# Retiming the second half of the decay-gate computation at the start of the chunk pipeline and changing its PSUM bank

A Trainium2 kernel in Tile, reviewed for correctness before it was run.

## The reference

~~~python
import math
import jax
import jax.numpy as jnp
from jax import lax
import numpy as np
D_MODEL = 1024
BATCH = 1
SEQ = 1024
DEPTH = 1
N_MIXERS = 2
EPS = 1e-6
GDN_QK_HEADS = 8
GDN_V_HEADS = 16
GDN_HEAD_DIM = 128
GDN_CONV = 4
GDN_CHUNK = 64
GDN_QK_W = GDN_QK_HEADS * GDN_HEAD_DIM
GDN_V_W = GDN_V_HEADS * GDN_HEAD_DIM
GDN_CONV_W = 2 * GDN_QK_W + GDN_V_W
GDN_IN = GDN_CONV_W + GDN_V_W + 2 * GDN_V_HEADS
NSA_HEADS = 16
NSA_GROUPS = 4
NSA_HPG = NSA_HEADS // NSA_GROUPS
NSA_HEAD_DIM = 64
NSA_CMP_LEN = 32
NSA_CMP_STRIDE = 16
NSA_SLC_LEN = 64
NSA_TOP_K = 8
NSA_WINDOW = 512
NSA_QBLOCK = 128
NSA_Q_W = NSA_HEADS * NSA_HEAD_DIM
NSA_KV_W = NSA_GROUPS * NSA_HEAD_DIM
NSA_IN = 2 * NSA_Q_W + 6 * NSA_KV_W + 3 * NSA_HEADS
REL_BUCKETS = 32
REL_MAX_DIST = 128
NEG_INF = -1e30
kernel_name = 'hybrid_gdn_nsa_adaln'
def rms_norm(x, g):
    xf = x.astype(jnp.float32)
    y = xf * lax.rsqrt(jnp.mean(xf * xf, axis=-1, keepdims=True) + EPS)
    return (y * g.astype(jnp.float32)).astype(x.dtype)
def l2norm(x):
    return x * lax.rsqrt(jnp.sum(x * x, axis=-1, keepdims=True) + EPS)
def rel_bucket(dist):
    n = jnp.maximum(dist, 0)
    max_exact = REL_BUCKETS // 2
    nf = jnp.maximum(n, 1).astype(jnp.float32)
    large = max_exact + (jnp.log(nf / max_exact) / math.log(REL_MAX_DIST / max_exact)
                         * (REL_BUCKETS - max_exact)).astype(jnp.int32)
    large = jnp.minimum(large, REL_BUCKETS - 1)
    return jnp.where(n < max_exact, n, large)
def head_bias(rel_bias, dist):
    b = rel_bias[rel_bucket(dist)]
    return jnp.transpose(b, (2, 0, 1)).reshape(NSA_GROUPS, NSA_HPG, dist.shape[0], dist.shape[1])
def causal_depthwise_conv(x, w):
    kw, ch = w.shape
    return lax.conv_general_dilated(x, w[:, None, :].astype(x.dtype), window_strides=(1,),
                                    padding=[(kw - 1, 0)], dimension_numbers=('NWC', 'WIO', 'NWC'),
                                    feature_group_count=ch)
def gated_deltanet(h, w_in, conv_w, a_log, dt_bias, norm_w, w_out):
    bsz, t, _ = h.shape
    nh, dh, cs = GDN_V_HEADS, GDN_HEAD_DIM, GDN_CHUNK
    nc = t // cs
    f32 = jnp.float32
    proj = h @ w_in
    qkv, z, b_lin, a_lin = jnp.split(proj, [GDN_CONV_W, GDN_CONV_W + GDN_V_W, GDN_CONV_W + GDN_V_W + nh], axis=-1)
    qkv = jax.nn.silu(causal_depthwise_conv(qkv, conv_w)).astype(f32)
    q, k, v = jnp.split(qkv, [GDN_QK_W, 2 * GDN_QK_W], axis=-1)
    rep = nh // GDN_QK_HEADS
    q = jnp.repeat(l2norm(q.reshape(bsz, t, GDN_QK_HEADS, dh)), rep, axis=2) * (dh ** -0.5)
    k = jnp.repeat(l2norm(k.reshape(bsz, t, GDN_QK_HEADS, dh)), rep, axis=2)
    v = v.reshape(bsz, t, nh, dh)
    beta = jax.nn.sigmoid(b_lin.astype(f32))
    g = -jnp.exp(a_log.astype(f32)) * jax.nn.softplus(a_lin.astype(f32) + dt_bias.astype(f32))
    to_chunks = lambda u: u.reshape(bsz, nc, cs, nh, -1).transpose(0, 3, 1, 2, 4)
    q, k, v = to_chunks(q), to_chunks(k), to_chunks(v)
    beta = to_chunks(beta)[..., 0]
    gc = jnp.cumsum(to_chunks(g)[..., 0], axis=-1)
    idx = jnp.arange(cs)
    lower = idx[:, None] >= idx[None, :]
    strict = idx[:, None] > idx[None, :]
    decay = jnp.exp(jnp.where(lower, gc[..., :, None] - gc[..., None, :], -jnp.inf))
    kb = k * beta[..., None]
    a_mat = jnp.where(strict, jnp.einsum('bhncd,bhnsd->bhncs', kb, k) * decay, 0.0)
    eye = jnp.eye(cs, dtype=f32)
    l_mat = a_mat + eye
    t_mat = lax.linalg.triangular_solve(l_mat, jnp.broadcast_to(eye, l_mat.shape), left_side=True,
                                        lower=True, unit_diagonal=True)
    u = jnp.einsum('bhncs,bhnsd->bhncd', t_mat, v * beta[..., None])
    w = jnp.einsum('bhncs,bhnsd->bhncd', t_mat, kb * jnp.exp(gc)[..., None])
    qk = jnp.where(lower, jnp.einsum('bhncd,bhnsd->bhncs', q, k) * decay, 0.0)
    g_last = gc[..., -1]
    k_dec = k * jnp.exp(g_last[..., None] - gc)[..., None]
    q_dec = q * jnp.exp(gc)[..., None]
    xs = tuple(jnp.moveaxis(a, 2, 0) for a in (q_dec, qk, u, w, k_dec, jnp.exp(g_last)))
    def step(state, inp):
        qd, qkc, uc, wc, kd, gl = inp
        v_new = uc - jnp.einsum('bhcd,bhde->bhce', wc, state)
        o = jnp.einsum('bhcd,bhde->bhce', qd, state) + jnp.einsum('bhcs,bhse->bhce', qkc, v_new)
        state = state * gl[..., None, None] + jnp.einsum('bhcd,bhce->bhde', kd, v_new)
        return state, o
    s0 = jnp.zeros((bsz, nh, dh, dh), f32)
    _, o = lax.scan(step, s0, xs)
    o = o.transpose(1, 0, 3, 2, 4).reshape(bsz, t, nh, dh)
    o = rms_norm(o, norm_w) * jax.nn.silu(z.reshape(bsz, t, nh, dh).astype(f32))
    return o.reshape(bsz, t, nh * dh).astype(h.dtype) @ w_out
def native_sparse_attention(h, w_in, cmp_pos, cmp_w1, cmp_w2, rel_bias, w_out):
    bsz, t, _ = h.shape
    nh, ng, hpg, dh = NSA_HEADS, NSA_GROUPS, NSA_HPG, NSA_HEAD_DIM
    f32 = jnp.float32
    proj = h @ w_in
    q = proj[..., :NSA_Q_W].reshape(bsz, t, ng, hpg, dh).transpose(0, 2, 3, 1, 4) * (dh ** -0.5)
    kv = proj[..., NSA_Q_W:NSA_Q_W + 6 * NSA_KV_W].reshape(bsz, t, 6, ng, dh)
    kc, vc, ks, vs, kw, vw = [kv[:, :, i] for i in range(6)]
    off = NSA_Q_W + 6 * NSA_KV_W
    gates = jax.nn.sigmoid(proj[..., off:off + 3 * nh].astype(f32)).reshape(bsz, t, ng, hpg, 3)
    gates = gates.transpose(0, 2, 3, 1, 4)
    z = proj[..., off + 3 * nh:]
    n_cmp = (t - NSA_CMP_LEN) // NSA_CMP_STRIDE + 1
    tok = jnp.arange(n_cmp)[:, None] * NSA_CMP_STRIDE + jnp.arange(NSA_CMP_LEN)[None, :]
    def compress(xk, i):
        blk = xk[:, tok] + cmp_pos[i][None, None, :, None, :]
        blk = blk.transpose(0, 1, 3, 2, 4).reshape(bsz, n_cmp, ng, NSA_CMP_LEN * dh)
        return (jax.nn.silu(blk @ cmp_w1[i]) @ cmp_w2[i]).transpose(0, 2, 1, 3)
    k_cmp = compress(kc, 0)
    v_cmp = compress(vc, 1)
    cmp_end = jnp.arange(n_cmp) * NSA_CMP_STRIDE + NSA_CMP_LEN - 1
    n_slc = t // NSA_SLC_LEN
    k_sel = min(NSA_TOP_K, n_slc)
    c_start = jnp.arange(n_cmp)[:, None] * NSA_CMP_STRIDE
    s_start = jnp.arange(n_slc)[None, :] * NSA_SLC_LEN
    overlap = (jnp.clip(jnp.minimum(c_start + NSA_CMP_LEN, s_start + NSA_SLC_LEN) - jnp.maximum(c_start, s_start), 0)
               .astype(f32) / NSA_CMP_LEN)
    ks_blk = ks.reshape(bsz, n_slc, NSA_SLC_LEN, ng, dh).transpose(0, 3, 1, 2, 4)
    vs_blk = vs.reshape(bsz, n_slc, NSA_SLC_LEN, ng, dh).transpose(0, 3, 1, 2, 4)
    gather = jax.vmap(jax.vmap(lambda kb, ix: kb[ix]))
    tbl = rel_bias.T.reshape(ng, hpg, REL_BUCKETS)
    gi = jnp.arange(ng)[None, :, None, None, None]
    hi = jnp.arange(hpg)[None, None, :, None, None]
    blk_id = jnp.arange(n_slc)
    pad = ((0, 0), (0, 0), (NSA_WINDOW, 0), (0, 0))
    kw_p = jnp.pad(kw.transpose(0, 2, 1, 3), pad)
    vw_p = jnp.pad(vw.transpose(0, 2, 1, 3), pad)
    def query_block(bi):
        q0 = bi * NSA_QBLOCK
        qb = lax.dynamic_slice_in_dim(q, q0, NSA_QBLOCK, axis=3)
        gb = lax.dynamic_slice_in_dim(gates, q0, NSA_QBLOCK, axis=3)
        tq = q0 + jnp.arange(NSA_QBLOCK)
        dist = tq[:, None] - cmp_end[None, :]
        valid = dist >= 0
        s = jnp.einsum('bghqd,bgkd->bghqk', qb, k_cmp).astype(f32) + head_bias(rel_bias, dist)
        s = jnp.where(valid, s, NEG_INF)
        p_cmp = jax.nn.softmax(s, axis=-1) * jnp.any(valid, axis=-1)[:, None].astype(f32)
        o_cmp = jnp.einsum('bghqk,bgkd->bghqd', p_cmp.astype(v_cmp.dtype), v_cmp)
        imp = jnp.einsum('bghqk,ks->bgqs', p_cmp, overlap)
        cur = tq // NSA_SLC_LEN
        forced = (blk_id[None, :] == 0) | (blk_id[None, :] == cur[:, None]) | (blk_id[None, :] == cur[:, None] - 1)
        causal_blk = blk_id[None, :] * NSA_SLC_LEN <= tq[:, None]
        imp = jnp.where(forced, jnp.inf, jnp.where(causal_blk, imp, -jnp.inf))
        _, sel = lax.top_k(imp, k_sel)
        n_s = k_sel * NSA_SLC_LEN
        k_g = gather(ks_blk, sel).reshape(bsz, ng, NSA_QBLOCK, n_s, dh)
        v_g = gather(vs_blk, sel).reshape(bsz, ng, NSA_QBLOCK, n_s, dh)
        pos = (sel[..., None] * NSA_SLC_LEN + jnp.arange(NSA_SLC_LEN)).reshape(bsz, ng, NSA_QBLOCK, n_s)
        dist_s = tq[None, None, :, None] - pos
        s = jnp.einsum('bghqd,bgqsd->bghqs', qb, k_g).astype(f32) + tbl[gi, hi, rel_bucket(dist_s)[:, :, None]]
        s = jnp.where((dist_s >= 0)[:, :, None], s, NEG_INF)
        o_slc = jnp.einsum('bghqs,bgqsd->bghqd', jax.nn.softmax(s, axis=-1).astype(v_g.dtype), v_g)
        kwb = lax.dynamic_slice_in_dim(kw_p, q0, NSA_WINDOW + NSA_QBLOCK, axis=2)
        vwb = lax.dynamic_slice_in_dim(vw_p, q0, NSA_WINDOW + NSA_QBLOCK, axis=2)
        tk = q0 - NSA_WINDOW + jnp.arange(NSA_WINDOW + NSA_QBLOCK)
        dist_w = tq[:, None] - tk[None, :]
        valid_w = (dist_w >= 0) & (dist_w < NSA_WINDOW) & (tk[None, :] >= 0)
        s = jnp.einsum('bghqd,bgkd->bghqk', qb, kwb).astype(f32) + head_bias(rel_bias, dist_w)
        s = jnp.where(valid_w, s, NEG_INF)
        o_win = jnp.einsum('bghqk,bgkd->bghqd', jax.nn.softmax(s, axis=-1).astype(vwb.dtype), vwb)
        return (gb[..., 0:1] * o_cmp.astype(f32) + gb[..., 1:2] * o_slc.astype(f32)
                + gb[..., 2:3] * o_win.astype(f32))
    outs = lax.map(query_block, jnp.arange(t // NSA_QBLOCK))
    o = outs.transpose(1, 0, 4, 2, 3, 5).reshape(bsz, t, nh * dh)
    o = o * jax.nn.silu(z.astype(f32))
    return o.astype(h.dtype) @ w_out
def setup_inputs(seed: int = 0) -> dict:
    key = jax.random.key(seed)
    ks = jax.random.split(key, 20)
    n_a = (DEPTH + N_MIXERS - 1) // N_MIXERS
    n_b = DEPTH // N_MIXERS
    nrm = lambda k, shape, scale: jax.random.normal(k, shape, jnp.float32) * scale
    dt = jnp.exp(jax.random.uniform(ks[7], (n_a, GDN_V_HEADS), jnp.float32, math.log(1e-3), math.log(1e-1)))
    return {
        'x': nrm(ks[0], (BATCH, SEQ, D_MODEL), 1.0),
        'c': nrm(ks[1], (BATCH, D_MODEL), 1.0),
        'ada_w': nrm(ks[2], (DEPTH, D_MODEL, 3 * D_MODEL), D_MODEL ** -0.5),
        'ada_b': nrm(ks[3], (DEPTH, 3 * D_MODEL), 0.01),
        'norm_g': 1.0 + nrm(ks[4], (DEPTH, D_MODEL), 0.05),
        'gdn_w_in': nrm(ks[5], (n_a, D_MODEL, GDN_IN), D_MODEL ** -0.5),
        'gdn_conv_w': nrm(ks[6], (n_a, GDN_CONV, GDN_CONV_W), GDN_CONV ** -0.5),
        'gdn_a_log': jnp.log(jax.random.uniform(ks[8], (n_a, GDN_V_HEADS), jnp.float32, 1.0, 16.0)),
        'gdn_dt_bias': dt + jnp.log(-jnp.expm1(-dt)),
        'gdn_norm_w': 1.0 + nrm(ks[9], (n_a, GDN_HEAD_DIM), 0.05),
        'gdn_w_out': nrm(ks[10], (n_a, GDN_V_W, D_MODEL), GDN_V_W ** -0.5),
        'nsa_w_in': nrm(ks[11], (n_b, D_MODEL, NSA_IN), D_MODEL ** -0.5),
        'nsa_cmp_pos': nrm(ks[12], (n_b, 2, NSA_CMP_LEN, NSA_HEAD_DIM), 0.1),
        'nsa_cmp_w1': nrm(ks[13], (n_b, 2, NSA_CMP_LEN * NSA_HEAD_DIM, NSA_HEAD_DIM), (NSA_CMP_LEN * NSA_HEAD_DIM) ** -0.5),
        'nsa_cmp_w2': nrm(ks[14], (n_b, 2, NSA_HEAD_DIM, NSA_HEAD_DIM), NSA_HEAD_DIM ** -0.5),
        'nsa_w_out': nrm(ks[15], (n_b, NSA_Q_W, D_MODEL), NSA_Q_W ** -0.5),
        'rel_bias': nrm(ks[16], (REL_BUCKETS, NSA_HEADS), 0.5),
        'final_g': 1.0 + nrm(ks[17], (D_MODEL,), 0.05),
    }
def reference(x, c, ada_w, ada_b, norm_g, gdn_w_in, gdn_conv_w, gdn_a_log, gdn_dt_bias, gdn_norm_w, gdn_w_out,
              nsa_w_in, nsa_cmp_pos, nsa_cmp_w1, nsa_cmp_w2, nsa_w_out, rel_bias, final_g):
    cond = jax.nn.silu(c)
    for i in range(DEPTH):
        mod = cond @ ada_w[i] + ada_b[i]
        shift, scale, gate = jnp.split(mod, 3, axis=-1)
        hdn = rms_norm(x, norm_g[i]) * (1.0 + scale[:, None, :]) + shift[:, None, :]
        j = i // N_MIXERS
        if i % N_MIXERS == 0:
            y = gated_deltanet(hdn, gdn_w_in[j], gdn_conv_w[j], gdn_a_log[j], gdn_dt_bias[j], gdn_norm_w[j], gdn_w_out[j])
        else:
            y = native_sparse_attention(hdn, nsa_w_in[j], nsa_cmp_pos[j], nsa_cmp_w1[j], nsa_cmp_w2[j], rel_bias, nsa_w_out[j])
        x = x + gate[:, None, :] * y
    return rms_norm(x, final_g)
_drawn_inputs = setup_inputs
def setup_inputs(seed=0):
    import zlib
    import numpy as np
    out = dict(_drawn_inputs(seed))
    spreads = {}
    factors = {'ada_b': 5.087}
    for name, (base, spread) in spreads.items():
        noise = np.random.default_rng([zlib.crc32(name.encode()), seed]).standard_normal(out[name].shape)
        drawn = base * np.exp(spread * noise) if base else spread * noise
        out[name] = jnp.asarray(drawn.astype(out[name].dtype))
    for name, factor in factors.items():
        out[name] = (out[name] * factor).astype(out[name].dtype)
    return out
~~~

## The kernel before

This version passed the check below.

Parts that the change does not touch are left out, as marked.

~~~python
import itertools
from contextlib import ExitStack
import concourse.bass as bass
import concourse.tile as tile
from concourse import mybir
from concourse._compat import with_exitstack
from concourse.masks import make_identity
F32 = mybir.dt.float32
F32R = mybir.dt.float32r
BF16 = mybir.dt.bfloat16
AF = mybir.ActivationFunctionType
ALU = mybir.AluOpType
PSUM = bass.MemoryType.PSUM
DRAM = bass.MemoryType.DRAM
P = 128
EPS = 1e-6
NEG = -1e30
XB, WB = 8, 3
WA0 = 7
EV_ACT = (0, 1, 3, 5)
KV = (0, 0, 6, 6, 6, 6, 6, 7)
WARM = 14
PRE = (3, 5)
ND, ND0 = 3, 2
ZQ = (3, 2, 2, 2, 2, 2, 2, 1, 0)
RG = 1
LEV1 = (0, 7)
LAG, ZB, WGB = 3, 3, 1
EARLY, NLAST = 4, 3
NE = 15
TURN = 40
MM = 216
START, START1 = 8000, 65000
D_G, D_RG = 6000, 11000
D_N, D_A0, D_A = 3000, 1500, 1000
D_L0, D_L1, D_L2, D_L3 = 46000, 1600, 1800, 1600
D_R, D_V, D_S = 500, 1100, 700
D_F0, D_F = 8000, 2000
@with_exitstack
def gdn_layer(ctx: ExitStack, tc: tile.TileContext, x, c, ada_w, ada_b, norm_g, w_in, conv_w, a_log, dt_bias,
              norm_w, w_out, final_g, out):
    nc = tc.nc
    B, T, D = x.shape
    KT = D // P
    NT = T // P
    HQ = 8
    HV = 16
    NTAP = conv_w.shape[1]
    TH = 512
    NHALF = T // TH
    NCT = 32
    Z0 = NCT * P
    BA0 = Z0 + HV * P
    x, c, ada_w, ada_b, norm_g = x[0], c, ada_w[0], ada_b, norm_g
    w_in, conv_w, w_out = w_in[0], conv_w[0], w_out[0]
    dram = ctx.enter_context(tc.tile_pool(name="dram", bufs=1, space=DRAM))
    const = ctx.enter_context(tc.tile_pool(name="const", bufs=1))
    wpool = ctx.enter_context(tc.tile_pool(name="wpool", bufs=2))
    ident = const.tile([P, P], F32, name="ident")
    make_identity(nc, ident)
    ones = const.tile([P, P], F32, name="ones")
    nc.gpsimd.memset(ones, 1.0)
    neg_half = const.tile([P, 8], F32, name="neg_half")
    nc.gpsimd.memset(neg_half, -0.5)
    pos_half = const.tile([P, 8], F32, name="pos_half")
    nc.gpsimd.memset(pos_half, 0.5)
    eps_c = const.tile([P, 1], F32, name="eps_c")
    nc.gpsimd.memset(eps_c, EPS)
    triu = const.tile([P, P], F32, name="triu")
    nc.gpsimd.affine_select(triu, ones, pattern=[[1, P]], compare_op=ALU.is_ge, fill=0.0, base=0,
                            channel_multiplier=-1)
    mask = const.tile([P, P], F32, name="mask")
    nc.vector.tensor_scalar(mask, triu, -1.0, -NEG, op0=ALU.add, op1=ALU.mult)
    cols = const.tile([P, 41], F32, name="cols")
    taps = const.tile([P, NTAP, NCT], F32, name="taps")
    scale_c = const.tile([P, KT], F32, name="scale_c")
    shift_c = const.tile([P, KT], F32, name="shift_c")
    normw_c = cols[:, 40:41]
    GS = [P, NT, HV]
    beta = const.tile(GS, F32, name="beta")
    ngc = const.tile(GS, F32, name="ngc")
    eall = const.tile([P, 3, NT * HV], F32, name="eall")
    egc, gle, kdec = [eall[:, i].rearrange("p (n h) -> p n h", h=HV) for i in range(3)]
    negc = const.tile(GS, F32, name="negc")
    o_dram = dram.tile([HV, P, T], F32, name="o_dram")
    z_dram = dram.tile([HV, P, T], F32, name="z_dram")
    gc_dram = dram.tile([HV, NT, P], F32, name="gc_dram")
    gate_dram = dram.tile([KT, P], F32, name="gate_dram")
    hpool = ctx.enter_context(tc.tile_pool(name="hpool", bufs=1, side="right"))
    def h_part(hf, part, dtype=F32R):
        name = f"h{hf}{part}"
        return hpool.tile([P, 4, TH], dtype, name=name, tag=name, bufs=1)
    h_hi, h_lo = [[[h_part(hf, p + q) for q in "ab"] for hf in range(NHALF)] for p in ("hi", "lo")]
    def split(raw, hi, lo):
        nc.scalar.copy(hi, raw)
        nc.gpsimd.tensor_tensor(lo, raw, hi.bitcast(F32), op=ALU.subtract)
    wv = w_in.rearrange("(k p) n -> p k n", p=P)
    ahead = {}
    def load_w(c0, m, pool, hi_tag="whi", lo_tag="wlo", bufs=2):
        if c0 in ahead:
            return ahead.pop(c0)
        hi = pool.tile([P, KT, P], F32R, name=hi_tag, tag=hi_tag, bufs=bufs)
        lo = pool.tile([P, KT, P], F32R, name=lo_tag, tag=lo_tag, bufs=bufs)
        for k4 in range(0, KT, 4):
            ks = slice(k4, k4 + 4)
            raw = wpool.tile([P, 4, P], F32, name="wraw", tag="wraw", bufs=3)
            nc.sync.dma_start(out=raw[:, :, :m], in_=wv[:, ks, c0:c0 + m])
            split(raw[:, :, :m], hi[:, ks, :m], lo[:, ks, :m])
        return hi, lo
    def project_k(w, m, half, ps, k):
        hi, lo = w
        nc.tensor.matmul(ps[:m], lhsT=hi[:, k, :m], rhs=h_hi[half][k // 4][:, k % 4], start=(k == 0), stop=False)
        nc.tensor.matmul(ps[:m], lhsT=hi[:, k, :m], rhs=h_lo[half][k // 4][:, k % 4], start=False, stop=False)
        nc.tensor.matmul(ps[:m], lhsT=lo[:, k, :m], rhs=h_hi[half][k // 4][:, k % 4], start=False, stop=(k == KT - 1))
    pp = ctx.enter_context(tc.tile_pool(name="pp", bufs=1, space=PSUM))
    nbuf = {"pj": 2, "tr": 2}
    banks = ["pj", "pj", "ks", "oq", "ts", "pot"]
    def bank(tag, shape=(P, TH)):
        return pp.tile(list(shape), F32, name=tag, tag=tag, bufs=nbuf.get(tag, 1))
    p0 = ExitStack()
    q0 = p0.enter_context(tc.tile_pool(name="q0", bufs=1))
    rows = q0.tile([41, P], F32, name="rows")
    nc.scalar.dma_start(out=rows[0:8], in_=c.rearrange("b (k p) -> (b k) p", p=P))
    nc.scalar.dma_start(out=rows[8:16], in_=norm_g.rearrange("b (k p) -> (b k) p", p=P))
    nc.scalar.dma_start(out=rows[16:40], in_=ada_b.rearrange("b (k p) -> (b k) p", p=P))
    nc.scalar.dma_start(out=rows[40:41], in_=norm_w)
    crow = q0.tile([P, P], F32, name="crow")
    nc.scalar.dma_start(out=crow, in_=conv_w.rearrange("j (k p) -> (j k) p", p=P))
    def columns():
        pt = bank("tr")
        nc.tensor.transpose(pt[:, :41], rows, ident[:41, :41])
        nc.scalar.copy(cols[:, 8:], pt[:, 8:41])
        nc.scalar.activation(cols[:, 0:8], pt[:, 0:8], AF.Silu)
        ptc = bank("tr", (P, P))
        nc.tensor.transpose(ptc, crow, ident)
        nc.scalar.copy(taps.rearrange("p j k -> p (j k)"), ptc)
    xT = q0.tile([P, KT, T], F32, name="xT")
    rstd = q0.tile([P, NT], F32, name="rstd")
    xts = []
    av = ada_w.rearrange("(k p) (s i n) -> p k s i n", p=P, s=3, n=P)
    was, accss = {}, {}
    def keep_warm(n):
        warm = bank("tr")
        for _ in range(n):
            nc.tensor.matmul(warm[:, :P], lhsT=ones, rhs=ident, start=True, stop=True)
    def x_load(t):
        xt = q0.tile([P, D], F32, name="xt", tag="xt", bufs=XB)
        nc.sync.dma_start(out=xt, in_=x[t * P:(t + 1) * P, :])
        xts.append(xt)
    def x_stat(t):
        r = rstd[:, t:t + 1]
        xn = q0.tile([P, D], BF16, name="xn", tag="xn", bufs=1)
        nc.scalar.activation(xn, xts[t], AF.Square, scale=D ** -0.5, accum_out=r)
        nc.gpsimd.tensor_tensor(r, r, eps_c, op=ALU.add)
        nc.gpsimd.tensor_tensor(r, r, neg_half[:, :1], op=ALU.pow)
    def x_scale(t):
        nc.vector.tensor_scalar_mul(xts[t], xts[t], rstd[:, t:t + 1])
    def x_turn(t):
        for kk in range(2):
            px = bank(banks[(2 * t + kk) % 6], (P, 4, P))
            for j in range(4):
                nc.tensor.transpose(px[:, j], xts[t][:, (4 * kk + j) * P:(4 * kk + j + 1) * P], ident)
            if kk == 0 and t in EV_ACT:
                nc.scalar.copy(xT[:, 0:4, t * P:(t + 1) * P], px)
            else:
                nc.vector.tensor_copy(xT[:, 4 * kk:4 * kk + 4, t * P:(t + 1) * P], px)
    def ada_load(i):
        wa = q0.tile([P, KT, 2, P], F32, name="wa", tag="wa", bufs=WB)
        for s in range(2):
            nc.sync.dma_start(out=wa[:, :, s], in_=av[:, :, s, i])
        was[i] = wa
    def ada_slice(wa, accs, ks=range(KT), k0=0):
        for k in ks:
            a = accs[:, k % 2]
            if k < 2:
                nc.vector.tensor_scalar_mul(a, wa[:, k - k0], cols[:, k:k + 1])
            else:
                nc.vector.scalar_tensor_tensor(a, wa[:, k - k0], cols[:, k:k + 1], a, op0=ALU.mult, op1=ALU.add)
        if KT - 1 in ks:
            nc.vector.tensor_tensor(accs[:, 0], accs[:, 0], accs[:, 1], op=ALU.add)
    def ada(i):
        wa, n = was[i], KV[i]
        if n == 0:
            return
        run = bank("tr", (P, 2, P))
        accss[i] = q0.tile([P, 2, P], F32, name="accs", tag="accs", bufs=3)
        nc.vector.tensor_scalar_mul(run, wa[:, 0], cols[:, 0:1])
        for k in range(1, n):
            nc.vector.scalar_tensor_tensor(run if k < n - 1 else accss[i], wa[:, k], cols[:, k:k + 1], run,
                                           op0=ALU.mult, op1=ALU.add)
    def modulate(i):
        pm = bank("tr")
        n = KV[i]
        for s in range(2):
            for k in range(n, KT):
                nc.tensor.matmul(pm[:, s:s + 1], lhsT=was[i][:, k, s], rhs=cols[:, k:k + 1], start=(k == n),
                                 stop=(n == 0 and k == KT - 1))
            if n:
                nc.tensor.matmul(pm[:, s:s + 1], lhsT=accss[i][:, s], rhs=ones[:, 0:1], start=(n == KT), stop=True)
        nc.vector.tensor_tensor(shift_c[:, i:i + 1], pm[:, 0:1], cols[:, 16 + i:17 + i], op=ALU.add)
        nc.vector.tensor_scalar(scale_c[:, i:i + 1], pm[:, 1:2], cols[:, 24 + i:25 + i], 1.0, op0=ALU.add,
                                op1=ALU.add)
        nc.vector.tensor_tensor(scale_c[:, i:i + 1], scale_c[:, i:i + 1], cols[:, 8 + i:9 + i], op=ALU.mult)
        for hf in range(NHALF):
            s = slice(hf * TH, (hf + 1) * TH)
            nc.scalar.activation(xT[:, i, s], xT[:, i, s], AF.Identity, scale=scale_c[:, i:i + 1],
                                 bias=shift_c[:, i:i + 1])
            nc.scalar.copy(h_hi[hf][i // 4][:, i % 4], xT[:, i, s])
            nc.gpsimd.tensor_tensor(h_lo[hf][i // 4][:, i % 4], xT[:, i, s],
                                    h_hi[hf][i // 4][:, i % 4].bitcast(F32), op=ALU.subtract)
    first = [(8 * P, P), (0, P), (BA0, 2 * HV)]
    w0, acc0 = [], []
    v3 = lambda a: a.rearrange("p (n h) -> p n h", h=HV)
    def gates():
        w4 = lambda name: wpool.tile([P, 4, P], F32, name=name, tag="wraw", bufs=3)
        ba = [w4("ba").rearrange("p a b -> p (a b)") for _ in range(NHALF)]
        gt = w4("gt")
        yv, u, sv, s2 = [gt[:, i] for i in range(4)]
        for hf in range(NHALF):
            nc.scalar.copy(ba[hf][:4 * HV], acc0[2][hf][:4 * HV])
        ptb = bank("tr").rearrange("p (n c) -> p n c", c=4 * HV)
        for n in range(NT):
            nc.tensor.transpose(ptb[:, n], ba[n // 4][:4 * HV, n % 4 * P:(n % 4 + 1) * P], ident[:4 * HV, :4 * HV])
        pba = q0.tile([P, NT, 2 * HV], F32, name="pba", tag="xn", bufs=1)
        nc.scalar.copy(pba, ptb[:, :, 2 * HV:])
        nc.vector.tensor_tensor(pba, pba, ptb[:, :, :2 * HV], op=ALU.add)
        gt = w4("gt")
        q, g, grow, below = [gt[:, i] for i in range(4)]
        gh = w4("gh")[:, 0]
        nc.gpsimd.tensor_tensor(below, ones, triu, op=ALU.subtract)
        nc.vector.tensor_tensor(v3(yv), pba[:, :, HV:], dtb[:, None, :].to_broadcast(GS), op=ALU.add)
        nc.scalar.activation(u, yv, AF.Abs)
        nc.scalar.activation(u, u, AF.Exp, scale=-1.0)
        nc.scalar.activation(beta, pba[:, :, 0:HV], AF.Exp, scale=-1.0)
        nc.vector.tensor_scalar_add(sv, u, 2.0)
        nc.vector.reciprocal(sv, sv)
        nc.vector.tensor_tensor(sv, sv, u, op=ALU.mult)
        nc.vector.tensor_tensor(s2, sv, sv, op=ALU.mult)
        nc.vector.tensor_scalar_mul(q, s2, 1.0 / 17.0)
        for d in (15, 13, 11, 9, 7, 5, 3):
            nc.vector.scalar_tensor_tensor(q, q, 1.0 / d, s2, op0=ALU.add, op1=ALU.mult)
        nc.vector.scalar_tensor_tensor(q, q, 1.0, sv, op0=ALU.add, op1=ALU.mult)
        nc.vector.tensor_scalar_max(yv, yv, 0.0)
        nc.vector.scalar_tensor_tensor(yv, q, 2.0, yv, op0=ALU.mult, op1=ALU.add)
        nc.vector.scalar_tensor_tensor(v3(g), v3(yv), -1.0, nea[:, None, :].to_broadcast(GS), op0=ALU.mult,
                                       op1=ALU.mult)
        yield 0, D_G
        pgc = bank("ts", (P, 4, P))
        nc.vector.tensor_copy(gh.rearrange("p (h n) -> p n h", n=NT), v3(g))
        nc.tensor.matmul(pgc[:, 3], lhsT=gh, rhs=triu, start=True, stop=True)
        nc.tensor.matmul(pgc[:, 0], lhsT=triu, rhs=g, start=True, stop=True)
        nc.tensor.matmul(pgc[:, 1], lhsT=ones, rhs=g, start=True, stop=True)
        nc.tensor.matmul(pgc[:, 2], lhsT=below, rhs=g, start=True, stop=True)
        nc.scalar.copy(grow, pgc[:, 3])
        nc.sync.dma_start(out=gc_dram.rearrange("h n c -> (h n) c"), in_=grow)
        nc.vector.tensor_scalar_mul(ngc, v3(pgc[:, 0]), -1.0)
        nc.scalar.activation(eall, pgc[:, 0:3], AF.Exp)
        nc.vector.tensor_scalar_mul(negc, egc, -1.0)
        nc.vector.tensor_scalar_add(beta, beta, 1.0)
        nc.vector.reciprocal(beta, beta)
        yield 650, 0
    GENG = {nc.tensor.engine, nc.vector.engine}
    raw0 = []
    dtb = const.tile([P, HV], F32, name="dtb")
    nea = const.tile([P, HV], F32, name="nea")
    nc.scalar.dma_start(out=dtb, in_=dt_bias[0:1, :].to_broadcast([P, HV]))
    nc.scalar.dma_start(out=nea, in_=a_log[0:1, :].to_broadcast([P, HV]))
    def first_w(j, load=False):
        c0, m = first[j]
        if load:
            raw = q0.tile([P, D], F32, name="w0raw", tag="xt", bufs=XB)[:, :KT * m].rearrange("p (k n) -> p k n", n=m)
            nc.sync.dma_start(out=raw, in_=wv[:, :, c0:c0 + m])
            raw0.append(raw)
            return
        both = q0.tile([P, KT, 2, m], F32R, name=f"w0{j}")
        nc.scalar.copy(both[:, :, 0], raw0[j])
        w0.append(both)
    def first_lo(j):
        hi, lo = w0[j][:, :, 0], w0[j][:, :, 1]
        nc.vector.tensor_tensor(lo, raw0[j], hi.bitcast(F32), op=ALU.subtract)
        w0[j] = (hi, lo) if j < 2 else w0[j].rearrange("p k s m -> p k (s m)")
    def first_project(i, j, hf):
        if not acc0:
            acc0.extend([bank(banks[2 * n + h]) for h in range(NHALF)] for n in range(3))
        if j < 2:
            project_k(w0[j], P, hf, acc0[j][hf], i)
        else:
            kw = dict(start=(i == 0), skip_group_check=True)
            nc.tensor.matmul(acc0[2][hf][:4 * HV], lhsT=w0[2][:, i], rhs=h_hi[hf][i // 4][:, i % 4], stop=False, **kw)
            nc.tensor.matmul(acc0[2][hf][:2 * HV], lhsT=w0[2][:, i, :2 * HV], rhs=h_lo[hf][i // 4][:, i % 4],
                             start=False, stop=(i == KT - 1), skip_group_check=True)
    with tc.manual_schedule(engines={nc.tensor.engine, nc.vector.engine, nc.scalar.engine, nc.gpsimd.engine}):
        act0 = q0.tile([P, 1], F32, name="act0")
        nc.scalar.activation(act0, eps_c, AF.Silu)
        keep_warm(18)
        for t in range(NT):
            x_load(t)
            if t == WA0:
                ada_load(0)
        for j in range(3):
            first_w(j, True)
        for i in (1, 2):
            ada_load(i)
        for t in range(3):
            x_stat(t)
        x_scale(0)
        for t in range(NT):
            if t + 1 < NT:
                x_scale(t + 1)
            if t == NT - 1:
                first_w(0)
            x_turn(t)
            if t == 0:
                columns()
            if t + 3 < NT:
                x_stat(t + 3)
        first_w(1)
        first_w(2)
        first_lo(0)
        modulate(0)
        keep_warm(WARM)
        first_lo(1)
        first_lo(2)
        units = []
        def drain(n):
            for _ in range(min(n, len(units))):
                first_project(*units.pop(0))
        for i in range(KT):
            if i + 3 < KT:
                ada_load(i + 3)
            if i > 0:
                drain(ND)
                if i + 1 < KT:
                    modulate(i + 1)
                if i + 2 < KT:
                    ada(i + 2)
                drain(1)
            for hf in range(NHALF):
                first_project(i, 2, hf)
            units += [(i, j, hf) for hf in range(NHALF) for j in range(2)]
            if i == 0:
                drain(ND0)
                modulate(1)
                ada(2)
                nc.scalar.activation(nea, nea, AF.Exp)
            if i in PRE:
                c0 = (9, 1)[PRE.index(i)] * P
                ahead[c0] = load_w(c0, P, wpool)
    gate_steps = gates()
    with tc.manual_schedule(engines=GENG):
        next(gate_steps)
        drain(len(units))
    p0.close()
    cp = ctx.enter_context(tc.tile_pool(name="cp", bufs=2))
    TTs = [cp.tile([P, 4, 2, P], F32, name=f"TT{i}", bufs=1) for i in range(3)]
    for t in TTs:
        nc.gpsimd.memset(t, 0.0)
    TE = cp.tile([96, 8, 64], F32, name="TE", bufs=1)
    nc.gpsimd.memset(TE[0:64], 0.0)
    class Conv:
        def __init__(self, ct):
            self.ct, self.prev = ct, None
        def __call__(self, ps, dst, tag="xb", bufs=2):
            xb = cp.tile([P, TH + NTAP - 1], F32, name="xb", tag=tag, bufs=bufs)
            if self.prev is None:
                nc.gpsimd.memset(xb[:, 0:NTAP - 1], 0.0)
            else:
                nc.vector.tensor_copy(xb[:, 0:NTAP - 1], self.prev[:, TH:])
            nc.scalar.copy(xb[:, NTAP - 1:], ps)
            tp = taps[:, :, self.ct:self.ct + 1]
            nc.scalar.mul(dst, ps, tp[:, NTAP - 1])
            for j in range(NTAP - 1):
                nc.vector.scalar_tensor_tensor(dst, xb[:, j:j + TH], tp[:, j], dst, op0=ALU.mult, op1=ALU.add)
            nc.scalar.activation(dst, dst, AF.Silu)
            self.prev = xb
    def new_kq():
        return [cp.tile([P, 2, TH], F32, name="kq", tag="kq", bufs=4) for _ in range(NHALF)]
    def project(w, m, half):
        ps = bank("pj")
        hi, lo = w
        for k in range(KT):
            for n, (a, b) in enumerate(((hi, h_hi), (hi, h_lo), (lo, h_hi))):
                nc.tensor.matmul(ps[:m], lhsT=a[:, k, :m], rhs=b[half][k // 4][:, k % 4], start=(k == 0 and n == 0),
                                 stop=(k == KT - 1 and n == 2))
                yield MM
        return ps
    def trans():
        return bank("tr", (P, 4, P))
    kq0 = new_kq()
    for j, ct in ((0, 8), (1, 0)):
        cv = Conv(ct)
        for hf in range(NHALF):
            cv(acc0[j][hf], kq0[hf][:, j], tag="vtok", bufs=3)
    def proj_kq(gi, kq):
        for j, ct in ((0, 8 + gi), (1, gi)):
            w = load_w(ct * P, P, wpool)
            cv = Conv(ct)
            for hf in range(NHALF):
                if j == 0:
                    kq.append(cp.tile([P, 2, TH], F32, name="kq", tag="kq", bufs=4))
                ps = yield from project(w, P, hf)
                cv(ps, kq[hf][:, j])
    class Group:
        pass
    def norms(gi, G):
        kq, h0 = G.kq, 2 * gi
        G.em, G.ktok, G.rinv, G.oeps, G.brk, G.bkd, G.TT = [], [], [], [], [], [], []
        em = cp.tile([P, 2, NT, P], F32, name="em", tag="em", bufs=2)
        nc.sync.dma_start(out=em.rearrange("p h n c -> p (h n c)"),
                          in_=gc_dram[h0:h0 + 2].rearrange("h n c -> (h n c)")[None, :].to_broadcast([P, 2 * T]))
        for n in range(NT):
            for h in range(2):
                nc.vector.scalar_tensor_tensor(em[:, h, n], em[:, h, n], ngc[:, n, h0 + h:h0 + h + 1], mask,
                                               op0=ALU.add, op1=ALU.add)
        nc.scalar.activation(em, em, AF.Exp)
        for hf in range(NHALF):
            n0 = 4 * hf
            ssk = cp.tile([P, 4], F32, name="ssk", tag="ssk")
            ssq = cp.tile([P, 4], F32, name="ssq", tag="ssq")
            ktok = cp.tile([P, 4, P], F32, name="ktok", tag="ktok", bufs=4)
            pk = trans()
            for j in range(4):
                nc.tensor.transpose(pk[:, j], kq[hf][:, 0, j * P:(j + 1) * P], ident)
            yield 430, 0
            nc.scalar.copy(ktok, pk)
            for j in range(4):
                nc.scalar.activation(pk[:, j], pk[:, j], AF.Square, accum_out=ssk[:, j:j + 1])
            pq = trans()
            for j in range(4):
                nc.tensor.transpose(pq[:, j], kq[hf][:, 1, j * P:(j + 1) * P], ident)
            yield 430, D_N
            for j in range(4):
                nc.scalar.activation(pq[:, j], pq[:, j], AF.Square, accum_out=ssq[:, j:j + 1])
            nc.vector.tensor_scalar_add(ssk, ssk, EPS)
            rinv = cp.tile([P, 4], F32, name="rinv", tag="rinv", bufs=4)
            nc.gpsimd.tensor_tensor(rinv, ssk, pos_half[:, :4], op=ALU.pow)
            nc.vector.reciprocal(ssk, ssk)
            oeps = cp.tile([P, 4], F32, name="oeps", tag="oeps", bufs=4)
            nc.vector.tensor_scalar(oeps, ssq, EPS, EPS * P, op0=ALU.add, op1=ALU.mult)
            brk = cp.tile([P, 4, 2], F32, name="brk", tag="brk", bufs=4)
            nc.vector.tensor_tensor(brk, beta[:, n0:n0 + 4, h0:h0 + 2], ssk[:, :, None].to_broadcast([P, 4, 2]),
                                    op=ALU.mult)
            bkd = cp.tile([P, 4, 2], F32, name="bkd", tag="bkd", bufs=4)
            nc.vector.tensor_tensor(bkd, brk, kdec[:, n0:n0 + 4, h0:h0 + 2], op=ALU.mult)
            for have, new in ((G.em, em[:, :, n0:n0 + 4]), (G.ktok, ktok), (G.rinv, rinv), (G.oeps, oeps), (G.brk, brk),
                              (G.bkd, bkd)):
                have.append(new)
    def stage_a(gi, G):
# ... lines 449 to 451 left out
        D1 = dram.tile([16, P, 32], F32, name="D1", tag="D1", bufs=2)
        D2 = dram.tile([16, 4, 16, 2, 32], F32, name="D2", tag="D2", bufs=2)
        yield 0, D_A0
        for hf in range(NHALF):
            em, brk = G.em[hf], G.brk[hf]
            at = cp.tile([P, 8, P], F32, name="at", tag="at", bufs=2)
# ... lines 458 to 471 left out
        ua = cp.tile([P, 32, 32], F32, name="ua", tag="ua", bufs=1)
# ... lines 473 to 475 left out
        tb = cp.tile([P, 16, 32], F32, name="tb", tag="tb", bufs=1)
        tm = cp.tile([P, 136], F32, name="tm", tag="tm", bufs=1)
# ... lines 478 to 494 left out
    def levels(gi, G, hf):
        TT = TTs[(2 * gi + hf) % 3]
# ... lines 497 to 514 left out
        pn = cp.tile([P, 8, 32], F32, name="pn", tag="pn2", bufs=1)
# ... lines 516 to 530 left out
        pn2 = cp.tile([P, 8, 64], F32, name="pn2", tag="pn2", bufs=1)
# ... lines 532 to 537 left out
    def values(gi, G, more):
# ... lines 539 to 545 left out
        def tiles():
            for h in range(2):
# ... lines 548 to 550 left out
                for hf in range(NHALF):
                    if h == 0:
                        G.vtok.append(cp.tile([P, 4, 2, P], F32, name="vtok", tag="vtok", bufs=3))
                    ps = yield from project(w, P, hf)
                    vT = cp.tile([P, TH], F32, name="vT", tag="vT")
# ... lines 556 to 567 left out
    def out_gate(head, G):
        w = load_w(Z0 + head * P, P, wpool)
        for hf in range(NHALF):
            ps = yield from project(w, P, hf)
            sz = cp.tile([P, TH], F32, name="sz", tag="sz")
# ... lines 573 to 575 left out
    def scan(gi, G):
        h0 = 2 * gi
        st = cp.tile([P, 2, P], F32, name="st", tag="st", bufs=1)
        late = []
        zs = {}
        def fetch():
            for n, _ in late:
                if n not in zs and len(zs) < ZB and G.gated[n // 4] == 2:
                    z = zs[n] = cp.tile([P, 2, P], F32, name="z", tag="z", bufs=ZB)
                    nc.sync.dma_start(out=z, in_=z_dram[h0:h0 + 2, :, n * P:(n + 1) * P].rearrange("h e t -> e h t"))
        def finish(n, o):
            pot = bank("pot", (P, 2, P))
            for h in range(2):
                nc.tensor.transpose(pot[:, h], o[:, h], ident)
            oT = cp.tile([P, 2, P], F32, name="oT", tag="oT")
# ... lines 591 to 596 left out
        def second(n, po, vh, o):
# ... lines 598 to 604 left out
            sso = cp.tile([P, 2], F32, name="sso", tag="sso")
            junk = cp.tile([P, P], BF16, name="junk", tag="junk", bufs=1)
# ... lines 607 to 614 left out
        for n in range(NT):
# ... lines 616 to 619 left out
            while len(late) > LAG:
                if can_finish():
                    finish(*late.pop(0))
                yield 0, 400
            pks = bank("ks", (P, 2, 2, P))
            if n > 0:
                nc.tensor.matmul(pks[:, 0], lhsT=kq[:, 0, js], rhs=st, start=True, stop=True)
                r = cp.tile([P, 2, P], F32, name="r", tag="r", bufs=1)
# ... lines 628 to 633 left out
                if n < NT - 1:
                    sg = cp.tile([P, 2, P], F32, name="sg", tag="sg", bufs=1)
                    nc.gpsimd.tensor_tensor(sg, st, gle[:, n, hs, None].to_broadcast([P, 2, P]), op=ALU.mult)
                yield 860, D_R
            else:
                r = vtok[:, 0]
            po = bank("oq", (P, 2, 2, P))
            o = cp.tile([P, 2, P], F32, name="o", tag="o", bufs=LAG + 2)
            vh = cp.tile([P, 2, P], F32, name="vh", tag="vh")
            pts = bank("ts", (P, 2, P))
            for h in range(2):
                nc.tensor.matmul(pts[:, h], lhsT=TT[:, j, h], rhs=r[:, h], start=True, stop=True)
            if n < NT - 1:
                vd = cp.tile([P, 2, P], F32, name="vd", tag="vd")
# ... lines 648 to 669 left out
    def residual_gate():
        yield 0, 4000
        gate_c = const.tile([P, KT], F32, name="gate_c")
        for i in range(KT):
            accs = cp.tile([P, 2, P], F32, name="accg", tag="accg", bufs=1)
            for k4 in range(0, KT, 4):
                wa = cp.tile([P, 4, P], F32, name="wag", tag="wag", bufs=WGB)
                nc.sync.dma_start(out=wa, in_=av[:, k4:k4 + 4, 2, i])
                ada_slice(wa, accs, range(k4, k4 + 4), k4)
            yield 0, D_RG
            pg = trans()
            nc.tensor.matmul(pg[:, 0, 0:1], lhsT=accs[:, 0], rhs=ones[:, 0:1], start=True, stop=True)
# ... lines 682 to 687 left out
        gate_r = cp.tile([KT, P], F32, name="gate_r", tag="accg", bufs=1)
        nc.scalar.copy(gate_r, pg[:KT, 1])
        nc.sync.dma_start(out=gate_dram, in_=gate_r)
    def load_wo(kt, hf, hl):
        whi, wlo = hl
        raw = wpool.tile([P, TH], F32, name="woraw", tag="wraw", bufs=3)
# ... lines 694 to 697 left out
    def load_wo2(kt):
        hl = [wpool.tile([P, D], F32R, name=n, tag=t, bufs=2) for n, t in (("wohi", "whi"), ("wolo", "wlo"))]
        ww = []
        for hf in range(2):
            s = slice(hf * TH, (hf + 1) * TH)
            raw = wpool.tile([P, TH], F32, name="woraw", tag="wraw", bufs=3)
# ... lines 704 to 707 left out
    def load_g(kt, tg, hl, pool=cp, tag="vT", bufs=2):
        src = pool.tile([P, TH], F32, name="gsrc", tag=tag, bufs=bufs)
# ... lines 710 to 714 left out
    def out_product(acc, t, gw, ww, first, last):
        (ghi, glo), (whi, wlo) = gw, ww
        ts = slice(t * P, (t + 1) * P)
        for n, (a, b) in enumerate(((ghi, whi), (ghi, wlo), (glo, whi))):
            nc.tensor.matmul(acc, lhsT=a[:, ts], rhs=b, start=(first and n == 0), stop=(last and n == 2))
    wos, gos, rows32 = [], [], []
    rows_of = lambda tg, t: slice((tg * 4 + t) * P, (tg * 4 + t + 1) * P)
# ... lines 722 to 727 left out
    def x_rows(tg):
        if tg == 0:
            ts = rows32[2:]
        else:
            ts = [cp.tile([P, D], F32, name="xr", tag="kq", bufs=4) for _ in range(2)]
            both = cp.tile([P, 2, D], F32, name="xr2", tag="em", bufs=2)
            ts += [both[:, 0], both[:, 1]]
        for t in range(4):
            nc.sync.dma_start(out=ts[t], in_=x[rows_of(tg, t), :])
            xrs[tg, t] = ts[t]
    def early():
        t0 = [h_part(0, n) for n in ("hia", "hib", "loa", "lob")]
# ... lines 740 to 750 left out
        for tg in range(2):
# ... lines 752 to 763 left out
            for n in range(4):
# ... lines 765 to 767 left out
                for t in ((0, 1), (2, 3), (2, 3), (0, 1))[n]:
                    acc = bank("pj")
                    for kt in range(EARLY):
                        out_product(acc, t, gs[kt], ws[kt], kt == 0, kt == EARLY - 1)
                        yield 3 * MM
                    s = slice(hf * TH, (hf + 1) * TH)
                    tmp = cp.tile([P, TH], F32, name="tmp", tag="xb")
# ... lines 775 to 798 left out
    with tc.manual_schedule(engines={nc.tensor.engine}):
# ... lines 800 to 805 left out
        for gi in range(-1, HQ):
# ... lines 807 to 830 left out
            if gi == RG:
                streams.append(residual_gate())
            drive(streams, filler, start=(D_G, START, START1) if gi < 0 else None, tail=tail if gi >= HQ - 2 else None)
        for _ in tail:
            pass
    gate_b, fg = rows32[:2]
    nc.sync.dma_start(out=fg, in_=final_g[None, :].to_broadcast([P, D]))
    banks = ["pj", "pj", "tr", "tr", "ks", "oq", "ts", "pot"]
    last = range(HV - NLAST, HV)
    wlast = None
    for tg in range(2):
        acc = [[bank(banks[2 * t + hf]) for hf in range(2)] for t in range(4)]
        for kt in range(EARLY, HV - NLAST):
            ww = load_wo2(kt)
            gw = load_g(kt, tg, [cp.tile([P, TH], F32R, name=n, tag=t, bufs=b)
# ... lines 846 to 849 left out
        if wlast is None:
            wos += [[cp.tile([P, TH], F32R, name=n, tag=t, bufs=b)
# ... lines 852 to 866 left out
        with tc.manual_schedule(engines={nc.vector.engine}):
            for t in range(4):
                if tg == 0:
                    yt = cp.tile([P, D], F32, name="yt", tag=("at", "at", "ua", "at")[t], bufs=(2, 2, 1, 2)[t])
                else:
                    yt = xrs[0, t]
                ss = cp.tile([P, 2], F32, name="ss", tag="ssk", bufs=2)
# ... lines 874 to 881 left out
_INS = ["x", "c", "ada_w", "ada_b", "norm_g", "gdn_w_in", "gdn_conv_w", "gdn_a_log", "gdn_dt_bias", "gdn_norm_w",
        "gdn_w_out", "final_g"]
def kernel(**inputs):
# ... lines 885 to 889 left out
    for name in _INS:
        a = np.ascontiguousarray(inputs[name])
        arrays[f"in_{name}"] = a
        args.append(nc.dram_tensor(f"in_{name}", a.shape, mybir.dt.from_np(a.dtype), kind="ExternalInput").ap())
    args.append(nc.dram_tensor("out_0", inputs["x"].shape, F32, kind="ExternalOutput").ap())
# ... lines 895 to 899 left out
~~~

## The change

The gate generator computes softplus on ScalarE and VectorE, then uses four small matmuls to form cumulative sums of the log decay, which feed `ngc`, `eall`, `negc` and the DRAM copy `gc_dram`. The change postpones that matmul step from 6000 to 11000 on the hand-built TensorE timeline, so projection matmuls fill the time while VectorE finishes its chain. The step's PSUM tile also moves from the single `ts` bank to the two-deep `tr` ring that the other transposes use.

~~~diff
--- before.py
+++ after.py
@@ -30,9 +30,9 @@
 NE = 15
 TURN = 40
 MM = 216
 START, START1 = 8000, 65000
-D_G, D_RG = 6000, 11000
+D_G, D_RG = 11000, 11000
 D_N, D_A0, D_A = 3000, 1500, 1000
 D_L0, D_L1, D_L2, D_L3 = 46000, 1600, 1800, 1600
 D_R, D_V, D_S = 500, 1100, 700
 D_F0, D_F = 8000, 2000
@@ -244,9 +244,9 @@
         nc.vector.scalar_tensor_tensor(yv, q, 2.0, yv, op0=ALU.mult, op1=ALU.add)
         nc.vector.scalar_tensor_tensor(v3(g), v3(yv), -1.0, nea[:, None, :].to_broadcast(GS), op0=ALU.mult,
                                        op1=ALU.mult)
         yield 0, D_G
-        pgc = bank("ts", (P, 4, P))
+        pgc = bank("tr", (P, 4, P))
         nc.vector.tensor_copy(gh.rearrange("p (h n) -> p n h", n=NT), v3(g))
         nc.tensor.matmul(pgc[:, 3], lhsT=gh, rhs=triu, start=True, stop=True)
         nc.tensor.matmul(pgc[:, 0], lhsT=triu, rhs=g, start=True, stop=True)
         nc.tensor.matmul(pgc[:, 1], lhsT=ones, rhs=g, start=True, stop=True)
~~~

## The check

The check is the build for the chip, then a run in the instruction-level simulator with its race detector on. The run must end, and the outputs must be finite and agree with the reference within bounds. The ways it can end:

A. it passes
B. a data race: two accesses to the same memory (SBUF, PSUM or DRAM) that nothing orders, a PSUM bank conflict among them
C. a semaphore race: a wait that different increments can meet, or an increment or clear that is not ordered with a wait and can change what the wait sees
D. deadlock or hang: instructions wait on each other for ever, whether the build finds the cycle, the simulator stops, or the run times out
E. NaN or inf turns up in an output or on the way
F. wrong values: finite, but they differ from the reference by more than the check allows
G. a read of memory that was never written or still holds another tile's data, or an access out of bounds
H. the build refuses the kernel: no space, an operand or instruction that the hardware rules do not allow, or a check of the builder such as low-precision accumulation
I. the chip stops the program with an error

## The review, before the run

**PSUM budget.** `nbuf` gives `pj` and `tr` two slots each, and `ks`, `oq`, `ts`, `pot` one each, eight banks in all. `bank("tr", (P, 4, P))` is 512 fp32, exactly one bank, so there is no space problem.

**Matmuls in `pgc`.** Each of the four is a complete start/stop group on its own 128 columns. Per the Trainium skill's PSUM page, a later start clears written bits, not data. No group accumulates further, so this is safe in either bank.

**Slot order on `tr`.** `ptb` is evacuated by ACT and VectorE before `pgc` is needed. The readers of `pgc` (`grow`, `ngc`, `eall`) do not depend on later TensorE work. A new `tr` user therefore only waits for evacuation, and no cycle shows. The old `ts` slot, held by `acc0[2][0]`, was already free.

**`wraw` ring (3 slots).** `gt` (holding `g`, `grow`, `below`) stays live across the longer delay. A filler that loaded weights meanwhile could need its slot, while TensorE sits on filler matmuls ahead of `pgc`.
- The delay now admits 11000 / 216 ≈ 50 matmuls instead of 27.
- The preloaded weights are tiles 9 and 1, exactly those of `proj_kq(1)`. They give 2 × 2 × 24 = 96 matmuls before another `wraw` tile is requested.
- No deadlock follows if that is the first filler.
- `gh` has its first write in the second half, so it takes a slot only then.

**Closed pool.** `pba` lives in `q0`, but only the first half reads it. Safe.

**Order of streams: least trusted.** `next(gate_steps)` discards the yielded `0, D_G`. The delay is supplied again in `start=(D_G, START, START1) if gi < 0`. Before, this was (6000, 8000, 65000); now it is (11000, 8000, 65000).

The second entry very probably starts the preparation of group 0, which begins with `norms`. START = 8000 fits the time at which the `kq0` convolutions are ready.

If `drive` picks streams by ready time, `norms(0)` is now traced 3000 before the gates' second half. Previously it came 2000 after.

`norms` has no yield before its first consumers of that half:
- The DMA into `em` reads `gc_dram[h0:h0 + 2]`. The only write is `nc.sync.dma_start(out=gc_dram..., in_=grow)`, after `yield 0, D_G`.
- `scalar_tensor_tensor(em..., ngc[...], mask)` reads `ngc`, written only by `tensor_scalar_mul(ngc, v3(pgc[:, 0]), -1.0)` in that same half.

Dependencies follow trace order. A read traced before the write gets no read-after-write wait; the later write is merely ordered behind it. Both are first-use buffers, so the read would find memory never written, NaN in the simulator, or a tile with no slot at build.

The next `norms` steps follow at about 8430 and 8860 + 3000 = 11860. So `brk` and `bkd`, which read `beta` and `kdec`, would fall after the gates at 11000. Only the `em` path is exposed, which is why the new value can look harmless.

**Races.** Once traced the wrong way round, the accesses are still ordered as write-after-read, so the race detector has little to report. Bank conflicts stay covered by the tracked dependencies.

**Numerics.** No formula changes. If the order held, the values would be unchanged.

**What remains open.** The bodies of `drive` and of the `gi` loop are not shown. A guard that holds `norms` until the gates finish, or a drive that gives the first stream absolute precedence, would make the version pass. Nothing visible supplies such a guard. A build-time complaint could also appear as a slot deadlock.

Chances: A 23%, B 3%, C 1%, D 9%, E 13%, F 3%, G 42%, H 5%, I 1%.

Forecast: G.

## The result

The version produced NaN or inf.

~~~text
NonfiniteError: gc_dram_90 has 262144 nan elements, 100%
~~~

## The repair

A later version passed the same check. Against the failing version:

~~~diff
--- before.py
+++ after.py
@@ -24,20 +24,20 @@
 ND, ND0 = 3, 2
 ZQ = (3, 2, 2, 2, 2, 2, 2, 1, 0)
 RG = 1
 LEV1 = (0, 7)
 LAG, ZB, WGB = 3, 3, 1
 EARLY, NLAST = 4, 3
 NE = 15
 TURN = 40
 MM = 216
-START, START1 = 8000, 65000
-D_G, D_RG = 11000, 11000
+START, START1 = 11000, 65000
+D_G, D_RG = 9500, 11000
 D_N, D_A0, D_A = 3000, 1500, 1000
 D_L0, D_L1, D_L2, D_L3 = 46000, 1600, 1800, 1600
 D_R, D_V, D_S = 500, 1100, 700
 D_F0, D_F = 8000, 2000
 @with_exitstack
 def gdn_layer(ctx: ExitStack, tc: tile.TileContext, x, c, ada_w, ada_b, norm_g, w_in, conv_w, a_log, dt_bias,
               norm_w, w_out, final_g, out):
     nc = tc.nc
     B, T, D = x.shape
@@ -239,19 +239,19 @@
         nc.vector.tensor_scalar_mul(q, s2, 1.0 / 17.0)
         for d in (15, 13, 11, 9, 7, 5, 3):
             nc.vector.scalar_tensor_tensor(q, q, 1.0 / d, s2, op0=ALU.add, op1=ALU.mult)
         nc.vector.scalar_tensor_tensor(q, q, 1.0, sv, op0=ALU.add, op1=ALU.mult)
         nc.vector.tensor_scalar_max(yv, yv, 0.0)
         nc.vector.scalar_tensor_tensor(yv, q, 2.0, yv, op0=ALU.mult, op1=ALU.add)
         nc.vector.scalar_tensor_tensor(v3(g), v3(yv), -1.0, nea[:, None, :].to_broadcast(GS), op0=ALU.mult,
                                        op1=ALU.mult)
         yield 0, D_G
-        pgc = bank("tr", (P, 4, P))
+        pgc = bank("ts", (P, 4, P))
         nc.vector.tensor_copy(gh.rearrange("p (h n) -> p n h", n=NT), v3(g))
         nc.tensor.matmul(pgc[:, 3], lhsT=gh, rhs=triu, start=True, stop=True)
         nc.tensor.matmul(pgc[:, 0], lhsT=triu, rhs=g, start=True, stop=True)
         nc.tensor.matmul(pgc[:, 1], lhsT=ones, rhs=g, start=True, stop=True)
         nc.tensor.matmul(pgc[:, 2], lhsT=below, rhs=g, start=True, stop=True)
         nc.scalar.copy(grow, pgc[:, 3])
         nc.sync.dma_start(out=gc_dram.rearrange("h n c -> (h n) c"), in_=grow)
         nc.vector.tensor_scalar_mul(ngc, v3(pgc[:, 0]), -1.0)
         nc.scalar.activation(eall, pgc[:, 0:3], AF.Exp)
~~~

## Which parts matter

Each of these was run through the same check:

- only the part of the repair at lines 33 to 34 (from `START, START1 = 8000, 65000`) of the failing version: passed the check
- only the part of the repair at lines 248 to 248 (from `pgc = bank("tr", (P, 4, P))`) of the failing version: produced NaN or inf, as before

## Why

**The fault.** Two constants set the order of a write and a read, and the change reversed them. `D_G` went from 6000 to 11000 while `START` stayed at 8000. They meet in `start=(D_G, START, START1) if gi < 0`, so the triple went from (6000, 8000, 65000) to (11000, 8000, 65000).

The gates' second half comes after `yield 0, D_G`. It holds the one write of `gc_dram` in the printed code: `nc.sync.dma_start(out=gc_dram.rearrange("h n c -> (h n) c"), in_=grow)`. The preparation of the first group begins in `norms`, which has no yield before its DMA into `em` reads `gc_dram[h0:h0 + 2]`. With the read stream due at 8000 and the write stream at 11000, the Python code issues the read first.

Tile derives its waits from the order in which instructions are traced. A read traced before the write gets no wait for that write; the write is merely kept behind the read. The DMA therefore fetches DRAM that nothing has written, and the simulator fills such memory with NaN.

**The message.** `gc_dram` itself has 16 × 8 × 128 = 16384 elements, so the count 262144 is not its size. It is the size of the view that `norms` reads: `.to_broadcast([P, 2 * T])` gives 128 × 2 × 1024 = 262144. The tool counted the source of the broadcast DMA, and 100% NaN means that none of those two heads' rows had been written. The `em` update that reads `ngc`, written in the same second half, comes after this DMA in the code. That fits `gc_dram` being the name reported.

**What repairs it.** The lines `START, START1 = 11000, 65000` and `D_G, D_RG = 9500, 11000` put the gates back in front, 9500 against 11000. The write is then traced before the read, and Tile adds the read-after-write waits for `gc_dram` and `ngc`. Run alone, these lines passed the check, with `pgc` still in `tr`.

This removes the cause and does not merely silence the check, since the missing waits then exist. It remains a matter of tuned numbers. No printed line states that `norms` must follow the gates, so a later retiming can break it again.

**What has nothing to do with it.** Moving `pgc` back to `bank("ts", (P, 4, P))` alone gave NaN or inf as before. The `tr` bank is neither the cause nor part of the cure.

**What stays open.** The two constants ran only together. By the arithmetic, lowering `D_G` to 9500 with `START` at 8000 would leave the order wrong, and raising `START` above 11000 with `D_G` unchanged would mend it; both are not run. The bodies of `drive` and of the `gi` loop are left out, so that `norms` is the stream started at `START`, and that streams are picked by due time, are inferred from the message and from the runs of the parts.

## On a chip

Very probably harmful: the program as traced has no wait that makes the read of `gc_dram` follow its write, so a chip would load whatever those bytes held and build the first group's decay factors from it, finite or not. This rests on the code and on Tile taking dependencies in trace order; what the memory would hold on a chip is not shown.

## The review in hindsight

The review named the cause and chose another letter. Its deciding step was to compare (6000, 8000, 65000) with (11000, 8000, 65000) and conclude that "`norms(0)` is now traced 3000 before the gates' second half". It also picked out the right DMA and the right missing wait, and it cleared the `tr` bank, which the runs of the parts bear out.

The slip is in the step from cause to symptom: "so the read would find memory never written, NaN in the simulator, or a tile with no slot at build." That sentence lists the actual outcome, yet the forecast gave E 13% and G 42%. `gc_dram` is a float32 DRAM tile that nothing had written. The simulator fills such memory with NaN, and here a finiteness check of the DMA's source reports that as NaN.

## What to carry to other kernels

When delays steer the order in which generators emit instructions, treat each delay as a dependency: list what each stream writes and reads between its yields, then compare the times at which those parts are due. Tile keeps conflicting accesses in the order in which they are traced, right or wrong, so a reader emitted early loses its wait for the write, and the race detector need not complain: the run here reported NaN, not a race. When a tool reports an element count, match it against the shape of each access; the count of a broadcast view can single out the reading instruction.
